# A change to a kernel

A Trainium2 kernel in Tile. Each change is traced through the code before it is run; then its result is given, and at the end why.

## The inputs

From the reference program:

~~~python
D_MODEL = 1024
BATCH = 1
SEQ = 256
DEPTH = 2
GRID_W = 64
CTX_LEN = 256
NA_HEAD_DIM = 64
NA_HEADS = (D_MODEL // 2) // NA_HEAD_DIM
NA_W = NA_HEADS * NA_HEAD_DIM
NA_WIN_R = 8
NA_WIN_C = 16
GDN_HEAD_DIM = 128
GDN_HEADS = (D_MODEL - NA_W) // GDN_HEAD_DIM
GDN_W = GDN_HEADS * GDN_HEAD_DIM
MIX_W = NA_W + GDN_W
GDN_CONV = 5
GDN_CHUNK = 64
ROPE_BASE = 10000.0
D_FF = 4 * D_MODEL
IN_COLS = 3 * NA_W + 4 * GDN_W + 4 * GDN_HEADS
N_MOD = 6
LN_EPS = 1e-5
NORM_EPS = 1e-6
DEEPNORM_ALPHA = (2 * DEPTH) ** 0.25
DEEPNORM_BETA = (8 * DEPTH) ** -0.25
kernel_name = 'hybrid_na_gdn_diffusion_block'
_drawn_inputs = setup_inputs
def setup_inputs(seed: int = 0) -> dict:
    key = jax.random.key(seed)
    ks = jax.random.split(key, 20)
    f32 = jnp.float32
    nrm = lambda k, s: jax.random.normal(k, s, f32)
    x = nrm(ks[0], (BATCH, SEQ, D_MODEL))
    c = nrm(ks[1], (BATCH, D_MODEL))
    ctx = nrm(ks[2], (BATCH, CTX_LEN, D_MODEL))
    c_ctx = nrm(ks[3], (D_MODEL,))
    w_ada = nrm(ks[4], (DEPTH, D_MODEL, N_MOD * D_MODEL)) * (0.5 * D_MODEL ** -0.5)
    b_ada = 0.02 * nrm(ks[5], (DEPTH, N_MOD * D_MODEL))
    w_in = nrm(ks[6], (DEPTH, D_MODEL, IN_COLS)) * D_MODEL ** -0.5
    conv_w = nrm(ks[7], (DEPTH, GDN_CONV, 3 * GDN_W)) * GDN_CONV ** -0.5
    a_log = jnp.log(jax.random.uniform(ks[8], (DEPTH, 2, GDN_HEADS), f32, minval=1.0, maxval=16.0))
    dt = jnp.exp(jax.random.uniform(ks[9], (DEPTH, 2, GDN_HEADS), f32,
                                    minval=math.log(1e-3), maxval=math.log(1e-1)))
    dt_bias = dt + jnp.log(-jnp.expm1(-dt))
    gdn_norm_w = 1.0 + 0.02 * nrm(ks[10], (DEPTH, GDN_HEAD_DIM))
    rpb = 0.02 * nrm(ks[11], (DEPTH, NA_HEADS, 2 * NA_WIN_R - 1, 2 * NA_WIN_C - 1))
    w_out = nrm(ks[12], (DEPTH, MIX_W, D_MODEL)) * (MIX_W ** -0.5 * DEEPNORM_BETA)
    ln1_g = 1.0 + 0.02 * nrm(ks[13], (DEPTH, D_MODEL))
    ln1_b = 0.02 * nrm(ks[14], (DEPTH, D_MODEL))
    w_mlp1 = nrm(ks[15], (DEPTH, D_MODEL, D_FF)) * D_MODEL ** -0.5
    w_mlp2 = nrm(ks[16], (DEPTH, D_FF, D_MODEL)) * (D_FF ** -0.5 * DEEPNORM_BETA)
    ln2_g = 1.0 + 0.02 * nrm(ks[17], (DEPTH, D_MODEL))
    ln2_b = 0.02 * nrm(ks[18], (DEPTH, D_MODEL))
    return {'x': x, 'c': c, 'ctx': ctx, 'c_ctx': c_ctx, 'w_ada': w_ada, 'b_ada': b_ada, 'w_in': w_in,
            'conv_w': conv_w, 'a_log': a_log, 'dt_bias': dt_bias, 'gdn_norm_w': gdn_norm_w, 'rpb': rpb,
            'w_out': w_out, 'ln1_g': ln1_g, 'ln1_b': ln1_b, 'w_mlp1': w_mlp1, 'w_mlp2': w_mlp2,
            'ln2_g': ln2_g, 'ln2_b': ln2_b}
def setup_inputs(seed=0):
    import zlib
    import numpy as np
    out = dict(_drawn_inputs(seed))
    spreads = {}
    factors = {'ctx': 3.495, 'b_ada': 3.369, 'a_log': 4.198, 'gdn_norm_w': 39.977, 'rpb': 200.0}
    for name, (base, spread) in spreads.items():
        noise = np.random.default_rng([zlib.crc32(name.encode()), seed]).standard_normal(out[name].shape)
        drawn = base * np.exp(spread * noise) if base else spread * noise
        out[name] = jnp.asarray(drawn.astype(out[name].dtype))
    for name, factor in factors.items():
        out[name] = (out[name] * factor).astype(out[name].dtype)
    return out
~~~

## The kernel

This version passes the check below. Parts that the changes do not touch are left out, as marked.

~~~python
import math
from contextlib import ExitStack
import numpy as np
import concourse.bass as bass
import concourse.bacc as _bacc
import concourse.tile as _tile
from concourse import mybir
from concourse.bass_utils import run_bass_kernel_spmd as _run
from concourse._compat import with_exitstack
F32 = mybir.dt.float32
F32R = mybir.dt.float32r
I32 = mybir.dt.int32
# ... lines 13 to 16 left out
L = 2
D = 1024
KT = 8
# ... lines 20 to 26 left out
C_ID, C_U, C_L, C_MA, C_MB, C_MC, C_CM, C_COS, C_SIN, C_END = 0, 128, 256, 384, 512, 640, 768, 832, 1088, 1344
# ... lines 28 to 55 left out
def layouts(x, c, ctx, c_ctx, w_ada, b_ada, w_in, conv_w, a_log, dt_bias, gdn_norm_w, rpb, w_out,
# ... lines 57 to 63 left out
    o["xtok"] = f(xt)
    o["xT"] = f(xt.T.reshape(8, 128, 512).transpose(1, 0, 2))
    o["cT"] = f(np.stack([c[0], c_ctx], -1).reshape(8, 128, 2).transpose(1, 0, 2))
    o["w_ada"] = w_ada
# ... lines 68 to 73 stand in the diff
    gq, gk, gv = (w_in[:, :, 1536 + 512 * i:1536 + 512 * (i + 1)] for i in range(3))
    z = w_in[:, :, 3072:3584]
    gd = np.stack([colblk(u, 4) for u in (gk, gq, gv)], 2)
    na = np.stack([colblk(u, 4) for u in (nk, nq)], 2)
    vz = np.stack([colblk(u, 4) for u in (nv, z)], 1)
# ... lines 79 to 85 stand in the diff
    cw = conv_w.reshape(L, 5, 3, 4, 128)[:, :, [1, 0, 2]]
    o["conv_w"] = f(cw.transpose(0, 4, 3, 2, 1)).reshape(L, 128, 60)
    o["ad"] = f(np.concatenate([a_log.reshape(L, 8), dt_bias.reshape(L, 8)], -1))
    o["gnw"] = gdn_norm_w.reshape(L, 128, 1)
    o["lnr"] = f(np.stack([ln1_g, ln1_b, ln2_g, ln2_b], 1))
    o["lnT"] = f(np.stack([ln1_g, ln1_b, ln2_g, ln2_b], 1).reshape(L, 4, 8, 128).transpose(0, 3, 1, 2)).reshape(L, 128, 32)
    rp = np.zeros((L, 8, 15, 127), np.float32)
    rp[..., 48:79] = rpb
# ... lines 94 to 100 stand in the diff
def body(ctx, tc, a, out, dump=None):
    nc = tc.nc
    V, S, G, PE, SP = nc.vector, nc.scalar, nc.gpsimd, nc.tensor, nc.sync
    dump = dump or (lambda name, ap: None)
    P0 = ctx.enter_context(tc.tile_pool(name="P0", bufs=1))
    PP = ctx.enter_context(tc.tile_pool(name="PP", bufs=1, space=PSUM))
    def acc(name):
        return PP.tile([128, 512], F32, name=name, tag="acc", bufs=2)
    def sm(name):
        return PP.tile([128, 512], F32, name=name, tag="g", bufs=3)
    def sn(name):
# ... lines 112 to 118 stand in the diff
    cm = cst[:, C_CM:C_CM + 64]
    cosT = cst[:, C_COS:C_COS + 256].rearrange("p (t d) -> p t d", t=2)
# ... lines 121 to 126 stand in the diff
        y, z = small(shape, "ry"), small(shape, "rz")
        i = small(shape, "ri", I32)
        V.tensor_scalar(i, x.bitcast(I32), 1, None, op0=ALU.logical_shift_right)
        V.tensor_scalar(y.bitcast(I32), i, -1.0, float(0x5F3759DF), op0=ALU.mult, op1=ALU.add)
        for k in range(3):
            V.tensor_tensor(z, y, y, op=ALU.mult)
            V.scalar_tensor_tensor(z, z, -0.5, x, op0=ALU.mult, op1=ALU.mult)
# ... lines 134 to 145 stand in the diff
    def mm3(o, l, r, start, stop):
        PE.matmul(o, l[0], r[0], start=start, stop=False)
        PE.matmul(o, l[0], r[1], start=False, stop=False)
        PE.matmul(o, l[1], r[0], start=False, stop=stop)
    def new_h(pool):
        return (pool.tile([128, KT, NTOK], F32R, name="hhi", tag="hhi"),
                pool.tile([128, KT, NTOK], F32R, name="hlo", tag="hlo"))
    cT = P0.tile([128, 8, 2], F32, name="cT")
    SP.dma_start(cT, a["cT"])
    ct = small([128, 8, 2], "ct")
    S.activation(ct, cT, AF.Tanh, scale=0.5)
    scT = P0.tile([128, 8, 32], F32, name="scT")
    V.memset(scT, 0.0)
# ... lines 159 to 169 stand in the diff
                PE.matmul(st["ps"][32 * g:32 * g + 32, :], scT[:, k, :], tiles[g // 2][:, 512 * (g % 2):512 * (g % 2) + 512],
                          start=(k == 0), stop=(k == 7), tile_position=(0, 32 * g))
# ... lines 172 to 182 stand in the diff
                mods[l] = P0.tile([128, 6, 2, 8], F32, name="mods", tag="mods", bufs=2)
            m = mods[l]
            pv = pt.rearrange("p j (a b s) -> p a b j s", a=2, b=2)
            for s in range(2):
                for i in range(2):
                    V.tensor_copy(m[:, 2 * gr + i, s, :].rearrange("p (b j) -> p b j", b=2), pv[:, i, :, :, s])
# ... lines 189 to 194 stand in the diff
        if l not in lnT:
            lnT[l] = P0.tile([128, 4, 8], F32, name="lnT", tag="lnT", bufs=2)
            SP.dma_start(lnT[l], a["lnT"][l].rearrange("p (a b) -> p a b", a=4))
        A = P0.tile([128, 2, 8], F32, name="mA", tag="mA", bufs=2)
        B = P0.tile([128, 2, 8], F32, name="mB", tag="mB", bufs=2)
        sh, sc = (0, 1) if which == 1 else (3, 4)
        V.tensor_scalar(A, m[:, sc], 1.0, None, op0=ALU.add)
        return A, B, m[:, sh]
    def fuse_cols(A, B, sh, l, ln):
        g = lnT[l][:, 2 * ln].unsqueeze(1).to_broadcast([128, 2, 8])
        b = lnT[l][:, 2 * ln + 1].unsqueeze(1).to_broadcast([128, 2, 8])
        V.tensor_tensor(B, A, b, op=ALU.mult)
        V.tensor_tensor(B, B, sh, op=ALU.add)
        V.tensor_tensor(A, A, g, op=ALU.mult)
    def seg(t):
        return 1 if t < 2 else 0
    def ln(MP, l, which, t, z, cols, h):
        st = small([128, 2, 6], "bst")
        for i in range(2):
            V.bn_stats(st[:, i], z[:, 512 * i:512 * i + 512])
        mv = small([128, 2], "bmv")
        V.bn_aggr(mv, st.rearrange("p a b -> p (a b)"))
        ve = small([128, 1], "ve")
        V.tensor_scalar(ve, mv[:, 1:2], LN_EPS, None, op0=ALU.add)
        rs = small([128, 1], "rs")
        rsq(rs, ve, [128, 1])
        nm = small([128, 1], "nm")
        V.scalar_tensor_tensor(nm, mv[:, 0:1], -1.0, rs, op0=ALU.mult, op1=ALU.mult)
        n = MP.tile([128, 1024], F32, name="lnn", tag="lnn", bufs=2)
        S.activation(n, z, AF.Identity, bias=nm, scale=rs)
        if h is not None:
            A, B = cols
            s = seg(t)
            for i in range(2):
                p = sn("lnp").rearrange("p (j c) -> p j c", j=4)
                for j in range(4):
                    PE.transpose(p[:, j], n[:, 512 * i + 128 * j:512 * i + 128 * j + 128], ident)
                hf = MP.tile([128, 4, 128], F32, name="lnh", tag="lnh", bufs=2)
                for j in range(4):
                    k = 4 * i + j
                    S.activation(hf[:, j], p[:, j], AF.Identity, bias=B[:, s, k:k + 1], scale=A[:, s, k:k + 1])
                dh = h[0][:, 4 * i:4 * i + 4, 128 * t:128 * t + 128]
                dl = h[1][:, 4 * i:4 * i + 4, 128 * t:128 * t + 128]
# ... lines 238 to 271 stand in the diff
        sb = [128, 4, 8]
        y, e, s, s2, po = (small(sb, "sp%d" % i, bufs=1) for i in range(5))
        bc = lambda ap: ap.unsqueeze(1).to_broadcast(sb)
        V.tensor_tensor(y, ptv[:, :, 8:16], bc(ad[:, 1]), op=ALU.add)
        V.scalar_tensor_tensor(e, y, -1.0, y, op0=ALU.mult, op1=ALU.max)
        S.activation(e, e, AF.Exp, scale=-1.0)
        V.tensor_scalar(s, e, 2.0, None, op0=ALU.add)
        V.reciprocal(s, s)
        V.tensor_tensor(s, s, e, op=ALU.mult)
        V.tensor_tensor(s2, s, s, op=ALU.mult)
# ... lines 282 to 285 left out
        V.tensor_tensor(po, po, s, op=ALU.mult)
        V.scalar_tensor_tensor(po, y, 0.0, po, op0=ALU.max, op1=ALU.add)
# ... lines 288 to 310 left out
        kd = P0.tile(sb, F32, name="kd", tag="kd")
        V.tensor_tensor(kd, gt, gc, op=ALU.subtract)
        V.tensor_scalar(kd, kd, 0.0, None, op0=ALU.min)
        S.activation(kd, kd, AF.Exp)
# ... lines 315 to 320 stand in the diff
        def proj_T(w, t0, name):
            ps = acc(name)
            for k in range(KT):
                mm3(ps[:, t0:], (w[0][:, 128 * k:128 * k + 128], w[1][:, 128 * k:128 * k + 128]),
                    (hT[0][:, k, t0:], hT[1][:, k, t0:]), k == 0, k == KT - 1)
            return ps
        def gdn_conv(h, kind):
            b = 3 * h + kind
# ... lines 329 to 347 stand in the diff
            pt = sm("gtr").rearrange("p (t c) -> p t c", t=4)
            for t in range(q0, 4):
                PE.transpose(pt[:, t], ac[:, 128 * t:128 * t + 128], ident)
            return pt, q0
        def gdn_head(h):
            ss = small([128, 2, 4], "gss")
            rs = small([128, 2, 4], "grs")
            tk = {}
            if last:
# ... lines 357 to 369 stand in the diff
                G.tensor_tensor(x_, x_, cosT, op=ALU.mult)
                G.tensor_tensor(x_, x_, ra, op=ALU.add)
            V.tensor_scalar(ss, ss, 4 * NORM_EPS, None, op0=ALU.add)
            rsq(rs, ss, [128, 2, 4])
            V.tensor_scalar(rs[:, 1], rs[:, 1], 128.0 ** -0.5, None, op0=ALU.mult)
            for kind in (0, 1):
                q0 = 2 if last and kind else 0
                x_ = tk[kind][:, q0:]
                V.tensor_tensor(x_, x_, rs[:, kind, q0:].unsqueeze(2).to_broadcast([128, 4 - q0, 128]), op=ALU.mult)
                pb = sm("gtb").rearrange("p (t c) -> p t c", t=4)
                for t in range(q0, 4):
                    PE.transpose(pb[:, t], tk[kind][:, t], ident)
# ... lines 382 to 394 stand in the diff
            for h in range(H):
                PE.matmul(ps[:, h], g[:, t, 4 * d + h:4 * d + h + 1].to_broadcast([128, 128]), mU if d == 0 else mL,
                          start=True, stop=True)
            return ps
# ... lines 399 to 419 left out
        MT = M.tile([128, 32, 32], F32, name="MT", tag="o4", bufs=2)
        Y = M.tile([128, 32, 32], F32, name="Y", tag="o4", bufs=2)
        for b in range(4):
            V.transpose(MT[q4[b]], U[q4[b], :, q4[b]].rearrange("p n i -> p i n"))
# ... lines 424 to 430 stand in the diff
                            Y[:, j:j + 1, 0:j].to_broadcast([128, m, j]), op=ALU.mult)
            V.tensor_tensor(Y[:, j + 1:, 0:j], Y[:, j + 1:, 0:j], tv, op=ALU.subtract)
        for b in range(4):
            V.transpose(XT[q4[b], :, q4[b]].rearrange("p n i -> p i n"), Y.rearrange("p i j -> p j i")[q4[b]])
# ... lines 435 to 471 left out
        vn, on = {}, {}
        done = {t: 0 for t in ts}
        def scan_step(step, d):
# ... lines 475 to 487 left out
            pv = sm("pvn").rearrange("p (h c) -> p h c", h=4)
# ... lines 489 to 513 left out
        def o_stage(t):
# ... lines 515 to 517 left out
            at = []
# ... lines 519 to 541 left out
            sq = tr("osq").rearrange("p (h c) -> p h c", h=4)
# ... lines 543 to 549 left out
        def o_final(t):
            px = sm("pox").rearrange("p (h c) -> p h c", h=4)
            for h in range(H):
                PE.transpose(px[:, h], on[t][:, h], ident)
            of = tr("ofin").rearrange("p (h c) -> p h c", h=4)
            for i in range(2):
                V.tensor_tensor(of[:, 2 * i:2 * i + 2], px[:, 2 * i:2 * i + 2], gzt[i][:, :, 128 * t:128 * t + 128], op=ALU.mult)
            to_mix(of, 4, 4, t)
# ... lines 558 to 584 stand in the diff
            if 1:
                for t in to:
                    lat = t >= 2
                    nkt = 4 if lat else 2
                    po_ = sn("po")[:, :130].rearrange("p (a d) -> p a d", a=2)
                    for a2 in range(2):
                        hs = slice(64 * a2, 64 * a2 + 64)
                        hd = 2 * hp + a2
                        ps = sn("pss")
                        PE.matmul(ps[:, :128 * nkt], nqT[hp][hs, 128 * t:128 * t + 128], nkT[hp][hs, :128 * nkt],
                                  start=True, stop=True)
                        p_ = tr2("p_")
                        nm = small([128, 1], "anm")
# ... lines 598 to 604 stand in the diff
                                                   scalar=mx, op0=ALU.add, op1=ALU.max, accum_out=mx2)
                            V.tensor_scalar(nm, mx2, -1.0, None, op0=ALU.mult)
                            S.activation(p_[:, 256:], p_[:, 256:], AF.Exp, bias=nm)
                        else:
# ... lines 609 to 614 left out
                        V.tensor_copy(pT[:, :128 * nkt], pp[:, :128 * nkt])
                        for kt_ in range(nkt):
                            PE.matmul(po_[:, a2], pT[:, 128 * kt_:128 * kt_ + 128], nv[:, kt_, hd], start=kt_ == 0, stop=kt_ == nkt - 1)
                    rc = small([128, 2, 1], "arc")
# ... lines 619 to 632 stand in the diff
                ps = proj_T(w, t0, "psn")
                dstt = M.tile([128, NTOK], F32, name="nqk", tag="nqk", bufs=4)
                if kind:
                    S.activation(dstt[:, t0:], ps[:, t0:], AF.Copy, scale=0.125)
                    nqT[hp] = dstt
                else:
# ... lines 639 to 656 stand in the diff
            dl = mT[1][:, k0:k0 + nk_, 128 * t:128 * t + 128]
            S.activation(dh, p, AF.Copy)
# ... lines 659 to 665 stand in the diff
    def gate_rows(MP, l, which, segs):
        gr, g0 = (1, 0) if which == 1 else (2, 2)
        G_ = MP.tile([128, 2, 1024], F32, name="grow", tag="grow")
        for s in segs:
            for i in range(2):
                r = 32 * (g0 + i) + s
                p = sm("pgr")
                PE.matmul(p, ident[:, r:r + 1].to_broadcast([128, 128]), adr[l, gr], start=True, stop=True)
                S.activation(G_[:, s, 512 * i:512 * i + 512], p, AF.Copy)
        return G_
    def ln_rows(MP, l, which):
        r = MP.tile([128, 2, 1024], F32, name="lnrow", tag="lnrow")
        for i in range(2):
            SP.dma_start(r[:, i], a["lnr"][l, 2 * (which - 1) + i].rearrange("(o x) -> o x", o=1).to_broadcast([128, 1024]))
        return r
    def z_update(MP, x_, ps, G_, s, half, first):
        tmp = MP.tile([128, 512], F32, name="ztmp", tag="ztmp", bufs=2)
        cs = slice(512 * half, 512 * half + 512)
        V.tensor_tensor(tmp, ps, G_[:, s, cs], op=ALU.mult)
        if first:
# ... lines 686 to 802 stand in the diff
    a = {k: nc.dram_tensor(k, v.shape, F32, kind="ExternalInput").ap() for k, v in arrs.items()}
    o = nc.dram_tensor("out_0_dram", (256, 1024), F32, kind="ExternalOutput").ap()
    with _tile.TileContext(nc) as tc:
# ... lines 806 to 808 left out
~~~

## The check

Each version is built for the chip and then run in the instruction-level simulator with its race detector on. The run must end, and the outputs must be finite and agree with the reference within bounds. A version can fail by a data race, a semaphore race, a deadlock, NaN or inf, wrong values, a read of memory that it has not written, or a refusal by the build. The simulator fills memory that was never written with NaN and refuses most reads of bytes that still belong to an earlier tile. Tile gives a tile its slot at its first write; tiles of one tag take their slots in the order in which the code first writes them, while other ready work may be reordered; a deadlock over slots is found when the kernel is built. The race detector takes semaphore waits and drains, with what follows from them, as order. Queue order serves between TensorE's matmuls and transposes, except in the row-tile case below; on another engine it does not order a compute instruction's write after an earlier compute instruction's read, whatever the distance. It also counts as data races, when nothing orders them, two engines on one PSUM bank and 32-partition quadrant, reads included; two matmuls from different row tiles of one tiling mode into one bank and quadrant; and two Pool instructions in which different Q7 cores both read or both write the same 16 partitions, the cores being counted from each operand's start partition. A wait on an engine's compute instruction covers its earlier compute instructions. Most reads of SBUF or PSUM bytes last written under another tensor's name are refused, padding included.

## Change 1, to the kernel above

~~~diff
--- before.py
+++ after.py
@@ -68,6 +68,9 @@
     ba = np.zeros((L, 3, 4, 32, 512), np.float32)
     ba[:, :, :, 0] = ba[:, :, :, 1] = b_ada.reshape(L, 3, 4, 512)
     o["b_ada"] = ba.reshape(L, 3, 128, 512)
+    b0 = np.zeros((2, 4, 32, 512), np.float32)
+    b0[:, 0:2] = ba[0, 0].reshape(2, 2, 32, 512).transpose(1, 0, 2, 3)
+    o["b_ada0"] = b0.reshape(2, 128, 512)
     def colblk(w, n):
         return w.reshape(L, 8, 128, n, 128).transpose(0, 3, 2, 1, 4)
     nq, nk, nv = (w_in[:, :, 512 * i:512 * (i + 1)] for i in range(3))
@@ -79,7 +82,9 @@
     o["w_gdn"] = f(gd).reshape(L, 12, 128, 1024)
     o["w_na"] = f(na).reshape(L, 8, 128, 1024)
     o["w_vz"] = f(vz).reshape(L, 2, 4, 128, 1024)
-    o["w_ba"] = f(w_in[:, :, 3584:3600].reshape(L, 8, 128, 16).transpose(0, 2, 1, 3)).reshape(L, 128, 128)
+    wb = np.zeros((L, 128, 8, 32), np.float32)
+    wb[..., :16] = w_in[:, :, 3584:3600].reshape(L, 8, 128, 16).transpose(0, 2, 1, 3)
+    o["w_ba"] = wb.reshape(L, 128, 256)
     o["w_out"] = f(w_out.reshape(L, 4, 2, 128, 2, 512).transpose(0, 4, 1, 3, 2, 5)).reshape(L, 2, 4, 128, 1024)
     o["w1"] = f(colblk(w_mlp1, 32)).reshape(L, 32, 128, 1024)
     o["w2"] = f(w_mlp2.reshape(L, 16, 2, 128, 2, 512).transpose(0, 4, 1, 3, 2, 5)).reshape(L, 2, 16, 128, 1024)
@@ -94,7 +99,7 @@
     c64 = np.arange(64)
     rp = rp[..., c64[None, :] - c64[:, None] + 63]
     rp = np.stack([rp[:, :, 5 - j:11 - j] for j in range(2)], 1)
-    o["rpb"] = f(rp.reshape(L, 2, 2, 4, 6, 64, 64).transpose(0, 2, 1, 5, 3, 4, 6)).reshape(L, 2, 128, 24 * 64)
+    o["rpb"] = f(rp.reshape(L, 2, 4, 2, 6, 64, 64).transpose(0, 2, 1, 5, 3, 4, 6)).reshape(L, 4, 128, 12 * 64)
     o["const"] = constants()
     return o
 @with_exitstack
@@ -112,7 +117,6 @@
         return PP.tile([128, 512], F32, name=name, tag="n", bufs=3)
     P_dram = ctx.enter_context(tc.tile_pool(name="PD", bufs=1, space=bass.MemoryType.DRAM))
     cst = P0.tile([128, C_END], F32, name="cst")
-    SP.dma_start(cst, a["const"])
     ident = cst[:, C_ID:C_ID + 128]
     mU, mL = cst[:, C_U:C_U + 128], cst[:, C_L:C_L + 128]
     MA, MB, MC = (cst[:, o:o + 128] for o in (C_MA, C_MB, C_MC))
@@ -121,6 +125,11 @@
     sinT = cst[:, C_SIN:C_SIN + 256].rearrange("p (t d) -> p t d", t=2)
     ones = P0.tile([128, 128], F32, name="ones")
     V.memset(ones, 1.0)
+    sel = P0.tile([128, 16], F32, name="sel")
+    def late_const():
+        V.tensor_tensor(sel, ident[:, 0:16], ident[:, 32:48], op=ALU.add)
+        V.tensor_tensor(sel, sel, ident[:, 64:80], op=ALU.add)
+        V.tensor_tensor(sel, sel, ident[:, 96:112], op=ALU.add)
     def small(shape, name, dt=F32, bufs=3):
         return P0.tile(shape, dt, name=name, tag="sm_" + name, bufs=bufs)
     def rsq(outp, x, shape):
@@ -134,12 +143,13 @@
             V.scalar_tensor_tensor(outp if k == 2 else y, z, 1.5, y, op0=ALU.add, op1=ALU.mult)
     def wraw(src, name="wraw"):
         r = P0.tile([128, 1024], F32, name=name, tag="wraw", bufs=4)
-        SP.dma_start(r, src)
+        if src is not None:
+            SP.dma_start(r, src)
         return r
     def wload(src):
         r = wraw(src)
-        hi = P0.tile([128, 1024], F32R, name="whi", tag="whi", bufs=2)
-        lo = P0.tile([128, 1024], F32R, name="wlo", tag="wlo", bufs=2)
+        hi = P0.tile([128, 1024], F32R, name="whi", tag="whi", bufs=3)
+        lo = P0.tile([128, 1024], F32R, name="wlo", tag="wlo", bufs=3)
         S.activation(hi, r, AF.Copy)
         V.tensor_tensor(lo, r, hi.bitcast(F32), op=ALU.subtract)
         return hi, lo
@@ -159,11 +169,11 @@
     V.scalar_tensor_tensor(ct, ct, 1.0, cT, op0=ALU.add, op1=ALU.mult)
     V.tensor_scalar(scT[:, :, 0:2], ct, 0.5, None, op0=ALU.mult)
     mods, adr = {}, {}
-    def ada_steps(l, gr):
+    def ada_steps(l, gr, bank):
         st = {}
         def step(k):
             if k == 0:
-                st["ps"] = acc("adaps")
+                st["ps"] = bank("adaps")
             tiles = [wraw(a["w_ada"][l, 128 * k:128 * (k + 1), 2048 * gr + 1024 * i:2048 * gr + 1024 * (i + 1)])
                      for i in range(2)]
             for g in range(4):
@@ -172,11 +182,11 @@
             if k == 7:
                 finish()
         def finish():
-            b = P0.tile([128, 512], F32, name="bad", tag="wraw", bufs=4)
-            SP.dma_start(b, a["b_ada"][l, gr])
+            b = wraw(None)
+            SP.dma_start(b[:, :512], a["b_ada"][l, gr])
             r = P0.tile([128, 512], F32, name="adr", tag="adr%d" % (gr if gr else 1))
-            V.tensor_tensor(r, st["ps"], b, op=ALU.add)
-            pt = sm("adat").rearrange("p (j c) -> p j c", j=4)
+            V.tensor_tensor(r, st["ps"], b[:, :512], op=ALU.add)
+            pt = bank("adat").rearrange("p (j c) -> p j c", j=4)
             for j in range(4):
                 PE.transpose(pt[:, j], r[:, 128 * j:128 * j + 128], ident)
             if gr == 0:
@@ -189,6 +199,31 @@
             if gr:
                 adr[l, gr] = r
         return [lambda k=k: step(k) for k in range(8)]
+    def ada_first():
+        m = mods[0] = P0.tile([128, 6, 2, 8], F32, name="mods", tag="mods", bufs=2)
+        for i in range(2):
+            ps = acc("adaps")
+            for k in range(8):
+                r = wraw(None)
+                src = a["w_ada"][0, 128 * k:128 * (k + 1), 0:2048].rearrange("p (m c) -> p m c", m=2)
+                SP.dma_start(r.rearrange("p (m c) -> p m c", m=2), src[:, :, 512 * i:512 * i + 512])
+                for mm in range(2):
+                    g = 2 * (k % 2) + mm
+                    PE.matmul(ps[32 * g:32 * g + 32, :], scT[:, k, :], r[:, 512 * mm:512 * mm + 512],
+                              start=(k < 2), stop=(k >= 6), tile_position=(0, 32 * g))
+            if i == 0:
+                SP.dma_start(cst, a["const"])
+            b = P0.tile([128, 512], F32, name="bad0", tag="adr1")
+            SP.dma_start(b, a["b_ada0"][i])
+            V.tensor_tensor(b, ps, b, op=ALU.add)
+            pt = sn("adat").rearrange("p (j c) -> p j c", j=4)
+            for j in range(4):
+                PE.transpose(pt[:, j], b[:, 128 * j:128 * j + 128], ident)
+            pv = pt.rearrange("p j (q m s) -> p q m j s", q=2, m=2)
+            for s in range(2):
+                d = m[:, 0:2, s, 4 * i:4 * i + 4]
+                V.tensor_copy(d, pv[:, 0, :, :, s])
+                V.tensor_tensor(d, d, pv[:, 1, :, :, s], op=ALU.add)
     lnT = {}
     def mod_cols(l, which):
         m = mods[l]
@@ -238,34 +273,43 @@
                 S.activation(dh, hf, AF.Copy)
                 V.tensor_tensor(dl, hf, dh.bitcast(F32), op=ALU.subtract)
         return n
-    def mixer(l, hT):
+    def start_proj(l, hT, blocks, cols):
+        c0, c1 = cols
+        for b, st in blocks.items():
+            if "ps" not in st:
+                st["ps"] = acc("psg")
+                st["w"] = wload(a["w_gdn"][l, b])
+            w = st["w"]
+            for k in range(KT):
+                mm3(st["ps"][:, c0:c1], (w[0][:, 128 * k:128 * k + 128], w[1][:, 128 * k:128 * k + 128]),
+                    (hT[0][:, k, c0:c1], hT[1][:, k, c0:c1]), k == 0, k == KT - 1)
+    def mixer(l, hT, pre, ctx_m):
         last = l == L - 1
         ts = range(4)
         to = range(2, 4) if last else range(4)
-        M = ctx_m.enter_context(tc.tile_pool(name="mix%d" % l, bufs=1))
+        M = ctx_m.enter_context(tc.tile_pool(name="mix%d" % l, bufs=1, reuse_waits="tile"))
         def tr(name, shape=(128, 512), dt=F32, bufs=None):
-            return M.tile(list(shape), dt, name=name, tag="tr", bufs=8)
+            return M.tile(list(shape), dt, name=name, tag="tr", bufs=6)
         cw = P0.tile([128, 12, 5], F32, name="cw", tag="cw")
         SP.dma_start(cw, a["conv_w"][l].rearrange("p (b k) -> p b k", b=12))
         ad = P0.tile([128, 2, 8], F32, name="ad", tag="ad")
         SP.dma_start(ad, a["ad"][l].rearrange("(o x) -> o x", o=1).to_broadcast([128, 16]).rearrange("p (a b) -> p a b", a=2))
         gnw = P0.tile([128, 1], F32, name="gnw", tag="gnw")
         SP.dma_start(gnw, a["gnw"][l])
-        wba = P0.tile([128, 128], F32, name="wba", tag="wba")
-        SP.dma_start(wba, a["w_ba"][l])
-        wbh = P0.tile([128, 8, 16], F32R, name="wbh", tag="wbh")
-        wbl = P0.tile([128, 8, 16], F32R, name="wbl", tag="wbl")
-        S.activation(wbh.rearrange("p a b -> p (a b)"), wba, AF.Copy)
-        V.tensor_tensor(wbl.rearrange("p a b -> p (a b)"), wba, wbh.rearrange("p a b -> p (a b)").bitcast(F32), op=ALU.subtract)
-        ps = acc("psba")
+        wba = P0.tile([128, 8, 32], F32, name="wba", tag="wba")
+        SP.dma_start(wba.rearrange("p a b -> p (a b)"), a["w_ba"][l])
+        ps = sn("psba")
         for k in range(KT):
-            mm3(ps[:16], (wbh[:, k], wbl[:, k]), (hT[0][:, k], hT[1][:, k]), k == 0, k == KT - 1)
+            g = k % 4
+            for i in range(2):
+                PE.matmul(ps[32 * g:32 * g + 32, :], wba[:, k], hT[i].bitcast(F32)[:, k], start=(k < 4 and i == 0),
+                          stop=(k >= 4 and i == 1), tile_position=(0, 32 * g))
         ba = tr("ba")
-        S.activation(ba[:16], ps[:16], AF.Copy)
+        S.activation(ba, ps, AF.Copy)
         pt = sm("bat")
         ptv = pt[:, :64].rearrange("p (t c) -> p t c", t=4)
         for t in ts:
-            PE.transpose(ptv[:, t], ba[:16, 128 * t:128 * t + 128], ident[:16, :16])
+            PE.matmul(ptv[:, t], ba[:, 128 * t:128 * t + 128], sel, start=True, stop=True)
         beta = P0.tile([128, 4, 8], F32, name="beta", tag="beta")
         S.activation(beta, ptv[:, :, 0:8], AF.Tanh, scale=0.5)
         V.tensor_scalar(beta, beta, 0.5, 0.5, op0=ALU.mult, op1=ALU.add)
@@ -315,6 +359,17 @@
         V.tensor_tensor(kd[:, :, 0:4], kd[:, :, 0:4], beta[:, :, 0:4], op=ALU.mult)
         if l == 0:
             dump("beta", beta), dump("g", g), dump("gc", gc)
+        U = M.tile([128, 32, 128], F32, name="U", tag="U")
+        XT = M.tile([128, 32, 128], F32, name="XT", tag="XT")
+        cnt = [0, 0]
+        cins = U.rearrange("p a b -> p (a b)")[:, :3640].rearrange("p (i s c) -> p i s c", i=7, s=2)
+        for i in range(7):
+            G.memset(cins[:, i, :, 0:2], 0.0)
+            G.memset(cins[:, i, :, 258:260], 0.0)
+        def ar(name):
+            cnt[0] += 1
+            i = cnt[0] % 8
+            return XT[:, 4 * i:4 * i + 4].rearrange("p a b -> p (a b)")
         kqT = [M.tile([128, 2, NTOK], F32, name="kqT%d" % h, tag="kqT%d" % h) for h in range(H)]
         ktok = [M.tile([128, 4, 128], F32, name="ktok%d" % h, tag="ktok%d" % h) for h in range(H)]
         vtok = [M.tile([128, 4, 128], F32, name="vtok%d" % h, tag="vtok%d" % h) for h in range(H)]
@@ -329,19 +384,20 @@
             lat_only = last and kind == 1
             t0 = 256 if lat_only else 0
             sg = 1 if lat_only else 0
-            w = wload(a["w_gdn"][l, b])
-            ps = proj_T(w, t0, "psg")
+            if b in pre:
+                ps = pre[b]["ps"]
+            else:
+                ps = proj_T(wload(a["w_gdn"][l, b]), t0, "psg")
             psv = ps.rearrange("p (s c) -> p s c", s=2)
-            cin = M.tile([128, 2, 260], F32, name="cin", tag="tr", bufs=8)
-            G.memset(cin[:, :, 0:2], 0.0)
-            G.memset(cin[:, :, 258:260], 0.0)
+            cnt[1] += 1
+            cin = cins[:, cnt[1] % 7]
             S.activation(cin[:, sg:, 2:258], psv[:, sg:], AF.Copy)
-            ac = tr("cacc")
+            ac = ar("cacc")
             av = ac.rearrange("p (s c) -> p s c", s=2)[:, sg:]
             S.activation(av, psv[:, sg:], AF.Copy, scale=cw[:, b, 2:3])
             for kk in (0, 1, 3, 4):
                 V.scalar_tensor_tensor(av, cin[:, sg:, kk:kk + 256], cw[:, b, kk:kk + 1], av, op0=ALU.mult, op1=ALU.add)
-            th = tr("cth")
+            th = ar("cth")
             S.activation(th[:, t0:], ac[:, t0:], AF.Tanh, scale=0.5)
             V.scalar_tensor_tensor(ac[:, t0:], th[:, t0:], 1.0, ac[:, t0:], op0=ALU.add, op1=ALU.mult)
             q0 = 2 if lat_only else 0
@@ -357,13 +413,13 @@
                 V.memset(ss, 1.0)
             for kind in (0, 1):
                 pt, q0 = gdn_conv(h, kind)
-                tk[kind] = ktok[h] if kind == 0 else tr("qtok").rearrange("p (t c) -> p t c", t=4)
+                tk[kind] = ktok[h] if kind == 0 else ar("qtok").rearrange("p (t c) -> p t c", t=4)
                 S.activation(tk[kind][:, q0:], pt[:, q0:], AF.Copy)
-                sq = tr("gsq").rearrange("p (t c) -> p t c", t=4)
+                sq = ar("gsq").rearrange("p (t c) -> p t c", t=4)
                 S.activation(sq[:, q0:], pt[:, q0:], AF.Square)
                 V.tensor_reduce(ss[:, kind, q0:], sq[:, q0:], axis=AX.X, op=ALU.add)
                 x_ = tk[kind][:, 2:4]
-                ra = tr("rope")[:, :256].rearrange("p (t c) -> p t c", t=2)
+                ra = ar("rope")[:, :256].rearrange("p (t c) -> p t c", t=2)
                 hv = lambda ap, i: ap.rearrange("p t (a s c) -> p (t a) s c", a=2, s=2)[:, :, i]
                 for i in range(2):
                     G.tensor_tensor(hv(ra, i), hv(x_, 1 - i), hv(sinT, i), op=ALU.mult)
@@ -382,13 +438,25 @@
                 S.activation(kqT[h][:, kind].rearrange("p (t c) -> p t c", t=4)[:, q0:], pb[:, q0:], AF.Copy)
             pt, _ = gdn_conv(h, 2)
             S.activation(vtok[h], pt, AF.Copy, scale=0.5)
+        def tr2(name):
+            return M.tile([128, 512], F32, name=name, tag="tr2", bufs=3)
+        nv = M.tile([128, 4, 8, 65], F32, name="nv", tag="nv")
+        G.memset(nv[:, :, :, 64:65], 1.0)
+        def proj_nv(hp):
+            w = wload(a["w_vz"][l, 0, hp])
+            ps = proj_T(w, 0, "psv")
+            vT = tr2("vT")
+            S.activation(vT, ps, AF.Copy)
+            pv_ = sn("pvt")
+            for t in ts:
+                PE.transpose(pv_[:, 128 * t:128 * t + 128], vT[:, 128 * t:128 * t + 128], ident)
+            S.activation(nv[:, :, 2 * hp:2 * hp + 2, 0:64], pv_.rearrange("p (t a d) -> p t a d", t=4, a=2), AF.Copy)
         for h in range(H):
             gdn_head(h)
+            proj_nv(h)
         if l == 0:
             for h in range(H):
                 dump("kT%d" % h, kqT[h]), dump("v%d" % h, vtok[h]), dump("kt%d" % h, ktok[h])
-        U = M.tile([128, 32, 128], F32, name="U", tag="U")
-        XT = M.tile([128, 32, 128], F32, name="XT", tag="XT")
         G.memset(XT, 0.0)
         def gcrow(t, d):
             ps = sm("gcr").rearrange("p (h c) -> p h c", h=4)
@@ -424,7 +492,7 @@
         S.activation(Y, MT, AF.Copy, scale=-1.0)
         V.memset(Y.rearrange("p a b -> p (a b)")[:, 0:1024:33], 1.0)
         for j in range(1, 31):
-            tm = M.tile([128, 256], F32, name="btmp", tag="tr", bufs=8)
+            tm = M.tile([128, 256], F32, name="btmp", tag="tr", bufs=6)
             m = 31 - j
             tv = tm[:, :m * j].rearrange("p (a b) -> p a b", a=m)
             V.tensor_tensor(tv, MT[:, j + 1:, j:j + 1].to_broadcast([128, m, j]),
@@ -558,27 +626,11 @@
         for step in range(4):
             for d in range(2):
                 scan_step(step, d)
-        def tr2(name):
-            return M.tile([128, 512], F32, name=name, tag="tr2", bufs=3)
-        for stp in extra:
-            stp()
-        del extra[:]
-        nv = M.tile([128, 4, 8, 65], F32, name="nv", tag="nv")
-        G.memset(nv[:, :, :, 64:65], 1.0)
         nqT, nkT = {}, {}
-        for hp in range(4):
-            w = wload(a["w_vz"][l, 0, hp])
-            ps = proj_T(w, 0, "psv")
-            vT = tr2("vT")
-            S.activation(vT, ps, AF.Copy)
-            pv_ = sn("pvt")
-            for t in ts:
-                PE.transpose(pv_[:, 128 * t:128 * t + 128], vT[:, 128 * t:128 * t + 128], ident)
-            S.activation(nv[:, :, 2 * hp:2 * hp + 2, 0:64], pv_.rearrange("p (t a d) -> p t a d", t=4, a=2), AF.Copy)
-        def load_bias(hh):
-            bias = M.tile([128, 24, 64], F32, name="bias", tag="bias")
-            SP.dma_start(bias, a["rpb"][l, hh].rearrange("p (e c) -> p e c", e=24))
-            G.tensor_tensor(bias, bias, cm.unsqueeze(1).to_broadcast([128, 24, 64]), op=ALU.add)
+        def load_bias(hp):
+            bias = M.tile([128, 12, 64], F32, name="bias", tag="bias")
+            SP.dma_start(bias, a["rpb"][l, hp].rearrange("p (e c) -> p e c", e=12))
+            G.tensor_tensor(bias, bias, cm.unsqueeze(1).to_broadcast([128, 12, 64]), op=ALU.add)
             return bias
         obs = {}
         def attend(hp, bias):
@@ -598,7 +650,7 @@
                         if lat:
                             mx, mx2 = small([128, 1], "amx"), small([128, 1], "amx2")
                             V.tensor_reduce(mx, ps[:, 0:256], axis=AX.X, op=ALU.max)
-                            e0 = 6 * (hd % 4) + 2 - 2 * (t - 2)
+                            e0 = 6 * a2 + 2 - 2 * (t - 2)
                             bia = bias[:, e0:e0 + 4, :]
                             V.tensor_tensor_reduce(out=p_[:, 256:].rearrange("p (e c) -> p e c", e=4),
                                                    in0=ps[:, 256:].rearrange("p (e c) -> p e c", e=4), in1=bia, scale=1.0,
@@ -619,14 +671,16 @@
                     V.reciprocal(rc, po_[:, :, 64:65])
                     ob = obs[hp, t] = M.tile([128, 2, 64], F32, name="ob", tag="ob", bufs=16)
                     V.tensor_tensor(ob, po_[:, :, 0:64], rc.to_broadcast([128, 2, 64]), op=ALU.mult)
-        def att_final(t):
-            px = sn("pxo").rearrange("p (h c) -> p h c", h=4)
-            for hp in range(4):
-                PE.transpose(px[:, hp], obs[hp, t].rearrange("p a d -> p (a d)"), ident)
-            to_mix(px, 0, 4, t)
-        for hp in range(4):
-            if hp % 2 == 0:
-                bias = load_bias(hp // 2)
+        def att_final(hp):
+            px = sn("pxo")
+            for t in to:
+                PE.transpose(px[:, 128 * t:128 * t + 128], obs[hp, t].rearrange("p a d -> p (a d)"), ident)
+            dh, dl = mT[0][:, hp, c_o:], mT[1][:, hp, c_o:]
+            S.activation(dh, px[:, c_o:], AF.Copy)
+            V.tensor_tensor(dl, px[:, c_o:], dh.bitcast(F32), op=ALU.subtract)
+        c_o = 256 if last else 0
+        def pair(hp):
+            bias = load_bias(hp)
             for kind in (0, 1):
                 w = wload(a["w_na"][l, 2 * hp + kind])
                 t0 = 256 if (last and kind) else 0
@@ -639,18 +693,23 @@
                     V.tensor_copy(dstt, ps)
                     nkT[hp] = dstt
             attend(hp, bias)
-        gz, gzt = {}, {}
+        gzt = {}
+        def proj_z(h):
+            if h % 2 == 0:
+                gzt[h // 2] = M.tile([128, 2, 512], F32, name="gz", tag="o4", bufs=2)
+            w = wload(a["w_vz"][l, 1, h])
+            ps = proj_T(w, c_o, "psz")
+            th = tr("zth")
+            S.activation(th[:, c_o:], ps[:, c_o:], AF.Tanh, scale=0.5)
+            gz = gzt[h // 2][:, h % 2]
+            V.scalar_tensor_tensor(gz[:, c_o:], th[:, c_o:], 1.0, ps[:, c_o:], op0=ALU.add, op1=ALU.mult)
+            G.tensor_scalar(gz[:, c_o:], gz[:, c_o:], gnw, 0.5, op0=ALU.mult, op1=ALU.mult)
+        pair(0)
+        pair(1)
         for h in range(H):
-            if h % 2 == 0:
-                gzt[h // 2] = gz["t"] = M.tile([128, 2, 512], F32, name="gz", tag="o4", bufs=2)
-            w = wload(a["w_vz"][l, 1, h])
-            t0 = 256 if last else 0
-            ps = proj_T(w, t0, "psz")
-            th = tr("zth")
-            S.activation(th[:, t0:], ps[:, t0:], AF.Tanh, scale=0.5)
-            gz[h] = gz["t"][:, h % 2]
-            V.scalar_tensor_tensor(gz[h][:, t0:], th[:, t0:], 1.0, ps[:, t0:], op0=ALU.add, op1=ALU.mult)
-            G.tensor_scalar(gz[h][:, t0:], gz[h][:, t0:], gnw, 0.5, op0=ALU.mult, op1=ALU.mult)
+            proj_z(h)
+        pair(2)
+        pair(3)
         mT = new_h(P0)
         def to_mix(p, k0, nk_, t):
             dh = mT[0][:, k0:k0 + nk_, 128 * t:128 * t + 128]
@@ -659,7 +718,11 @@
             V.tensor_tensor(dl, p, dh.bitcast(F32), op=ALU.subtract)
         for t in to:
             o_final(t)
-            att_final(t)
+        for hp in range(4):
+            att_final(hp)
+        for gr in (1, 2):
+            for stp in ada_steps(l, gr, sm):
+                stp()
         if l == 0:
             dump("mT", mT[0].bitcast(F32)), dump("mTl", mT[1].bitcast(F32))
         return mT
@@ -686,117 +749,140 @@
             V.scalar_tensor_tensor(x_[:, cs], x_[:, cs], ALPHA, tmp, op0=ALU.mult, op1=ALU.add)
         else:
             V.tensor_tensor(x_[:, cs], x_[:, cs], tmp, op=ALU.add)
-    def tok_mm(srcs, half, kmap, tt, sink, alt):
+    def tok_mm(src, half, order, kmap, tt, sink, alt):
         pss = {}
         for i, t in enumerate(tt):
             two = (i >= 2) if len(tt) == 4 else half
             pss[t] = alt("pst2") if two else acc("pst2")
-        n = len(srcs)
-        for kp in range(n):
-            w = wload(srcs[kp])
+        n = len(order)
+        for i, kp in enumerate(order):
+            w = wload(src(half, kp))
             for k2 in range(2):
-                k = 2 * kp + k2
                 for t in tt:
                     ws = slice(512 * k2, 512 * k2 + 512)
-                    mm3(pss[t], kmap(k, t), (w[0][:, ws], w[1][:, ws]), k == 0, k == 2 * n - 1)
+                    mm3(pss[t], kmap(2 * kp + k2, t), (w[0][:, ws], w[1][:, ws]), i + k2 == 0, i == n - 1 and k2 == 1)
         for t in tt:
-            sink(t, pss[t])
-    extra = []
-    for stp in ada_steps(0, 0):
-        stp()
-    with ExitStack() as ctx_m:
-        hT = new_h(P0)
-        A, B, sh = mod_cols(0, 1)
-        with tc.tile_pool(name="xin", bufs=1) as XP:
-            for k in range(KT):
-                xk = XP.tile([128, 512], F32, name="xk", tag="xk", bufs=4)
-                SP.dma_start(xk, a["xT"][:, k])
-                for s in range(2):
-                    cs = slice(256, 512) if s == 0 else slice(0, 256)
-                    V.tensor_scalar(xk[:, cs], xk[:, cs], A[:, s, k:k + 1], sh[:, s, k:k + 1], op0=ALU.mult, op1=ALU.add)
-                S.activation(hT[0][:, k], xk, AF.Copy)
-                V.tensor_tensor(hT[1][:, k], xk, hT[0][:, k].bitcast(F32), op=ALU.subtract)
-        dump("h0", hT[0].bitcast(F32))
-        for gr in (1, 2):
-            extra += ada_steps(0, gr)
-        mT = mixer(0, hT)
+            sink(t, half, pss[t])
+    ada_first()
+    late_const()
+    hT = new_h(P0)
+    A, B, sh = mod_cols(0, 1)
+    with tc.tile_pool(name="xin", bufs=1) as XP:
+        for k in range(KT):
+            xk = XP.tile([128, 512], F32, name="xk", tag="xk", bufs=8)
+            SP.dma_start(xk, a["xT"][:, k])
+            for s in range(2):
+                cs = slice(256, 512) if s == 0 else slice(0, 256)
+                V.tensor_scalar(xk[:, cs], xk[:, cs], A[:, s, k:k + 1], sh[:, s, k:k + 1], op0=ALU.mult, op1=ALU.add)
+            S.activation(hT[0][:, k], xk, AF.Copy)
+            V.tensor_tensor(hT[1][:, k], xk, hT[0][:, k].bitcast(F32), op=ALU.subtract)
+    dump("h0", hT[0].bitcast(F32))
+    pre = {}
     x1d = P_dram.tile([256, 1024], F32, name="x1d")
     for l in range(L):
+        with ExitStack() as ctx_m:
+            mT = mixer(l, hT, pre, ctx_m)
         last = l == L - 1
         to = range(2, 4) if last else range(4)
+        groups = ([2], [3]) if last else ([0, 1], [2, 3])
         segs = (0,) if last else (0, 1)
-        hTn = None
-        with tc.tile_pool(name="mlp%d" % l, bufs=1) as MP:
+        t0 = 256 if last else 0
+        width = 512 - t0
+        nb, nq_ = 8, 4
+        with tc.tile_pool(name="mlp%d" % l, bufs=1, reuse_waits="tile") as MP:
             xr = {}
             for t in to:
                 xr[t] = MP.tile([128, 1024], F32, name="x%d" % t, tag="x%d" % t)
                 SP.dma_start(xr[t], a["xtok"][128 * t:128 * t + 128] if l == 0 else x1d[128 * (t - 2):128 * (t - 1)])
-            G_ = gate_rows(MP, l, 1, segs)
-            for half in range(2):
-                tok_mm([a["w_out"][l, half, kp] for kp in range(4)], half,
-                       lambda k, t: (mT[0][:, k, 128 * t:128 * t + 128], mT[1][:, k, 128 * t:128 * t + 128]), to,
-                       lambda t, ps: z_update(MP, xr[t], ps, G_, 1 if t < 2 else 0, half, True), sm)
+            G1 = gate_rows(MP, l, 1, segs)
+            rows = ln_rows(MP, l, 1)
             A, B, sh = mod_cols(l, 2)
             fuse_cols(A, B, sh, l, 0)
             h2 = new_h(MP)
-            rows = ln_rows(MP, l, 1)
-            for t in to:
+            def ln1(t):
                 n = ln(MP, l, 1, t, xr[t], (A, B), h2)
                 G.tensor_tensor(xr[t], n, rows[:, 0], op=ALU.mult)
                 G.tensor_tensor(xr[t], xr[t], rows[:, 1], op=ALU.add)
+            at = {}
+            def mlp1(b, key, c0, c1):
+                w = wload(a["w1"][l, b])
+                ps = sm("pm1")
+                for k in range(KT):
+                    mm3(ps[:, c0:c1], (w[0][:, 128 * k:128 * k + 128], w[1][:, 128 * k:128 * k + 128]),
+                        (h2[0][:, k, c0:c1], h2[1][:, k, c0:c1]), k == 0, k == KT - 1)
+                if key not in at:
+                    at[key] = (MP.tile([128, width], F32R, name="ah", tag="ah", bufs=nb),
+                               MP.tile([128, width], F32R, name="al", tag="al", bufs=nb))
+                r = MP.tile([128, 512], F32, name="mr", tag="mr", bufs=3)
+                S.activation(r[:, c0:c1], ps[:, c0:c1], AF.Relu)
+                V.tensor_tensor(r[:, c0:c1], r[:, c0:c1], r[:, c0:c1], op=ALU.mult)
+                ah, al = (x[:, c0 - t0:c1 - t0] for x in at[key])
+                S.activation(ah, r[:, c0:c1], AF.Copy)
+                V.tensor_tensor(al, r[:, c0:c1], ah.bitcast(F32), op=ALU.subtract)
+            def zu1(t, half, ps):
+                z_update(MP, xr[t], ps, G1, 1 if t < 2 else 0, half, True)
+            def mk(k, t):
+                return mT[0][:, k, 128 * t:128 * t + 128], mT[1][:, k, 128 * t:128 * t + 128]
+            npre = 0 if last else 4
+            for gi, grp in enumerate(groups):
+                for half in range(2):
+                    tok_mm(lambda h_, kp: a["w_out"][l, h_, kp], half, (2, 3, 0, 1), mk, grp, zu1, sm)
+                if gi == 1:
+                    for b in range(npre):
+                        mlp1(b, b, 0, 256)
+                for t in grp:
+                    ln1(t)
+            for b in range(npre):
+                mlp1(b, b, 256, 512)
             if l == 0:
                 dump("x1_2", xr[2]), dump("h2", h2[0].bitcast(F32))
-            G_ = gate_rows(MP, l, 2, segs)
-            if not last:
-                for gr in range(3):
-                    extra += ada_steps(l + 1, gr)
-            t0 = 256 if last else 0
-            nq_ = 2 if last else 4
-            nb = 32 // nq_
-            nstep = 0
+            G2 = gate_rows(MP, l, 2, segs)
+            extra = [] if last else ada_steps(l + 1, 0, acc)
+            rows2 = ln_rows(MP, l, 2)
+            def ln2(t):
+                n = ln(MP, l, 2, t, xr[t], None if last else (A2, B2), hTn)
+                if last:
+                    for i in range(2):
+                        cs = slice(512 * i, 512 * i + 512)
+                        V.tensor_tensor(xr[t][:, cs], n[:, cs], rows2[:, 0, cs], op=ALU.mult)
+                        V.tensor_tensor(xr[t][:, cs], xr[t][:, cs], rows2[:, 1, cs], op=ALU.add)
+                        SP.dma_start(out[128 * (t - 2):128 * (t - 1), cs], xr[t][:, cs])
+                elif t >= 2:
+                    G.tensor_tensor(xr[t], n, rows2[:, 0], op=ALU.mult)
+                    G.tensor_tensor(xr[t], xr[t], rows2[:, 1], op=ALU.add)
+                    SP.dma_start(x1d[128 * (t - 2):128 * (t - 1)], xr[t])
             for qd in range(nq_):
-                at = {}
-                for b in range(nb):
-                    w = wload(a["w1"][l, nb * qd + b])
-                    ps = sm("pm1")
-                    for k in range(KT):
-                        mm3(ps[:, t0:], (w[0][:, 128 * k:128 * k + 128], w[1][:, 128 * k:128 * k + 128]),
-                            (h2[0][:, k, t0:], h2[1][:, k, t0:]), k == 0, k == KT - 1)
-                    r = MP.tile([128, 512], F32, name="mr", tag="mr", bufs=3)
-                    S.activation(r[:, t0:], ps[:, t0:], AF.Relu)
-                    V.tensor_tensor(r[:, t0:], r[:, t0:], r[:, t0:], op=ALU.mult)
-                    w_ = 512 - t0
-                    ah = MP.tile([128, w_], F32R, name="ah", tag="ah", bufs=nb)
-                    al = MP.tile([128, w_], F32R, name="al", tag="al", bufs=nb)
-                    S.activation(ah, r[:, t0:], AF.Copy)
-                    V.tensor_tensor(al, r[:, t0:], ah.bitcast(F32), op=ALU.subtract)
-                    at[b] = (ah, al)
-                    if extra:
+                for b in range(npre if qd == 0 else 0, nb):
+                    mlp1(nb * qd + b, (qd, b) if qd else b, t0, 512)
+                    if extra and qd == 1:
                         extra.pop(0)()
                 def kmap(k, t):
                     o = 128 * t - t0
-                    return at[k][0][:, o:o + 128], at[k][1][:, o:o + 128]
-                for half in range(2):
-                    tok_mm([a["w2"][l, half, nb // 2 * qd + kp] for kp in range(nb // 2)], half, kmap, to,
-                           lambda t, ps: z_update(MP, xr[t], ps, G_, 1 if t < 2 else 0, half, qd == 0), sn)
-            for stp in extra:
-                stp()
-            del extra[:]
-            rows = ln_rows(MP, l, 2)
-            if not last:
-                A, B, sh = mod_cols(l + 1, 1)
-                fuse_cols(A, B, sh, l, 1)
-                hTn = new_h(P0)
-            for t in to:
-                n = ln(MP, l, 2, t, xr[t], None if last else (A, B), hTn)
-                if last or t >= 2:
-                    G.tensor_tensor(xr[t], n, rows[:, 0], op=ALU.mult)
-                    G.tensor_tensor(xr[t], xr[t], rows[:, 1], op=ALU.add)
-                    SP.dma_start(out[128 * (t - 2):128 * (t - 1)] if last else x1d[128 * (t - 2):128 * (t - 1)], xr[t])
-        if not last:
-            dump("h1", hTn[0].bitcast(F32))
-            with ExitStack() as ctx_m:
-                mT = mixer(l + 1, hTn)
+                    x = at[(qd, k) if qd else k]
+                    return x[0][:, o:o + 128], x[1][:, o:o + 128]
+                def zu2(t, half, ps):
+                    z_update(MP, xr[t], ps, G2, 1 if t < 2 else 0, half, qd == 0)
+                src = lambda h_, kp: a["w2"][l, h_, nb // 2 * qd + kp]
+                if qd < nq_ - 1:
+                    for half in range(2):
+                        tok_mm(src, half, range(nb // 2), kmap, to, zu2, sn)
+                else:
+                    hTn = None
+                    if not last:
+                        A2, B2, sh = mod_cols(l + 1, 1)
+                        fuse_cols(A2, B2, sh, l, 1)
+                        hTn = new_h(P0)
+                    pre = {} if last else {0: {}, 2: {}}
+                    for gi, grp in enumerate(groups):
+                        for half in range(2):
+                            tok_mm(src, half, range(nb // 2), kmap, grp, zu2, sn)
+                        if gi == 1 and not last:
+                            start_proj(l + 1, hTn, pre, (0, 256))
+                        for t in grp:
+                            ln2(t)
+                    if not last:
+                        start_proj(l + 1, hTn, pre, (256, 512))
+        hT = hTn
 def kernel(**inputs):
     arrs = layouts(**inputs)
     nc = _bacc.Bacc("TRN2", target_bir_lowering=False, num_devices=1)
~~~

### Trace

1. Hunks in order.
- `layouts`: new `b_ada0`; `w_ba` padded to 32 columns; `rpb` per head pair.
- The `cst` DMA moves; new `sel`.
- `wraw(None)`; `whi`/`wlo` bufs 2→3.
- `ada_steps` takes its PSUM tag; new `ada_first` (`acc`, `sn`, `adr1`).
- `start_proj` fills `acc` tiles in two column halves; `tr` 8→6; `reuse_waits="tile"`.
- `psba`: fp32, four column tiles, `sn`, folded by `sel`.
- Conv scratch inside `U` (7 slices) and `XT` (8 slices); `proj_nv` moves up.
- `load_bias`, `e0`, `att_final`, `pair`, `proj_z` reshaped or reordered; gate groups at the mixer's end.
- `tok_mm` takes `order`; MLP in token groups, `nb` 8 in both layers.

2. Is `cst` read before its moved load? The matmuls of `i = 0` use `scT` and `r` only. `SP.dma_start(cst, ...)` precedes the first `PE.transpose(..., ident)`, and `late_const()` follows `ada_first()`. The load needs nothing that needs `ident`.

3. `ada_first`. `g = 2*(k%2) + mm`: k=0 starts quadrants 0 and 1, k=1 starts 2 and 3, k=4 adds to 0 and 1, k=6 and 7 stop. The Trainium skill, "PSUM — Partial Sum Buffer", states that a starting matmul clears bits only in the quadrants it writes, so the four groups are independent. `ba[0,0]` is indexed `2m + half`; the transpose gives `b0[i, m]`, and rows 2 and 3 stay zero, so the bias enters once. `pv[:, q, :, :, s]` is [p, m, j], feature `512i + 128j + p`, landing at index `4i + j` of `m[:, 0:2, s]`. Each VectorE instruction has one PSUM input. The single `adr1` slot passes from `i = 0` to `i = 1` after four transposes.

4. `psba`. k=0..3 with i=0 start quadrants 0..3; k=4..7 add; all 128 partitions are written, rows 16..31 of each quadrant with zeros from `wb`. `S.activation(ba, ps, AF.Copy)` therefore reads written data only. `sel[p, c]` is 1 for p = c, 32+c, 64+c, 96+c, so `ba.T @ sel` sums the four partial results. The four matmuls into `ptv` each start and stop; clearing bits leaves earlier data. Both operands are F32 after `bitcast(F32)`, and hi plus lo restores the value.

5. `start_proj`: does the second start spoil columns 0:256? That group stopped at k=7 and receives no later matmul; the start for 256:512 clears bits, not data. Columns 0:256 of `hTn` come from `ln2(0)`, `ln2(1)` in group 0; 256:512 from group 1, before the second call. Blocks 0 and 2 are kinds 0 and 2, never `lat_only`.

6. Slots held by `pre`. Both `acc` slots are taken after the half-0 `pst2` tiles have been read by `zu2`. Until `gdn_head(0)` nothing asks for `acc`: `ln` and `psba` use `sn`, `bat` uses `sm`. Kind 0 frees one slot with its two ScalarE reads, b=1 takes it, kind 2 frees the other. Two of three `whi` slots stay live across `ln2`, which loads no weights. The cycle does not form.

7. Scratch rings. Head 0 calls `ar` for cacc 1, cth 2, gsq 3, rope 4, cacc 5, cth 6, qtok 7, gsq 0, rope 1, then cacc 2, cth 3. `qtok` is last read by the `gtb` transposes, before kind 2 allocates, so no live slice is reissued; later heads repeat the same distances. `cins` spans 7×2×260 = 3640 of 4096 columns. The pads 0:2 and 258:260 are zeroed once per layer and `cin[:, sg:, 2:258]` never covers them. With `lat_only`, writes and reads both begin at `t0`, `sg` or `q0`. The slices belong to tiles `U` and `XT`, so the names match and Tile orders the accesses; `G.memset(XT, 0.0)` follows them. All Pool operands start at partition 0, so the same core serves the same 16 partitions.

8. Bias. The stacked array is [L, j, 8, 6, 64, 64]; the new reshape gives head `2hp + a2`, free order (a2, e, c). For a2=1, t=2, `e0 = 8` reads 8:12; for a2=0, t=3, it reads 0:4. Both lie within 12 and name head `hd`.

9. `mT` shares the single `hhi`/`hlo` slot with `hT`. Its first write, in `o_final`, comes after `pair(3)`, the last reader of `hT`. `att_final(hp)` writes `mT[:, hp, c_o:]`, the bytes that `mk` reads for t in `to`; its VectorE read of `px` depends on `dh`, which orders it after ScalarE on that bank. All 16 `ob` tiles fit `bufs=16`.

10. `tr` at six. Printed users (`ba`, `btmp`, `zth`, `ofin`) are short-lived. How many `tr` tiles the scan and `o_stage` keep live is decided in lines that are left out.

11. MLP. Order (2,3,0,1) starts at i=0, k2=0 and stops at i=3, k2=1, covering k=0..7. `mlp1(b, b, 0, 256)` needs `ln1(0)`, `ln1(1)`, done in group 0; the 256:512 pass completes tiles 0..3, and qd=0 adds 4..7, eight of eight slots. Layer 1: `w2` index `4qd + kp` reaches 15, `w1` 31. `extra` runs eight steps in qd=1 and finishes at b=7 with `adat` in the second `acc` slot, before that quarter's `tok_mm`. Its `adr1` write follows the reads for `G1`. `G2` and `rows2` are written after the last readers of `G1` and `rows`. Groups 1 and 2 of `mods` are filled before `mod_cols(l, 2)`.

12. Space in layer 0's MLP, per partition. `MP`: 16+8+8+32+8+4+4+6+32 = 118 KiB = 120,832 B. `P0` printed: `cst` 5,376, `ones` 512, `sel` 64, `wraw` 16,384, `whi`/`wlo` 24,576, `hhi`/`hlo` 32,768, `cT`/`ct`/`scT` 1,280, `adr` 4,096, `mods`/`lnT`/`mA`/`mB` 1,280, `cw`/`ad`/`gnw`/`wba` about 1,376, `beta`/`kd`/`sp` 896, other small tags about 1,700: about 90,300 B. The sum is near 211,100 B. The Trainium skill, "SBUF — State Buffer", gives about 208 KiB usable, about 212,800 B. About 1,700 B remain for the gate tiles in left-out lines; the printed ones of that kind take 128 B each. In the mixer `P0` grows by 7,744 B while `tr` and `bias` shrink by 7,168 B, a net 576 B on a total that cannot be formed.

13. Weighing. No printed line yields a certain fault. Possible ones, both met at build: a slot deadlock from six `tr` slots, resting on unseen lines, and an SBUF overflow, where the printed sum fits narrowly. The riskiest new access is the ScalarE read of `pre[b]["ps"]` after two starts in one bank; it is closed by `k == KT - 1` ending the first half before the second begins. The version is expected to pass.

Verdict before the run: it passes the check (chance of passing: 62 in 100).

### Result

The version passed the check.

## Why change 1 passed

A near version deadlocked:

~~~text
DeadlockException: Deadlock detected!
Tile gss_7738 (needed by I-7740, InstMemset from kernel.py::413) is waiting for a slot of tag 'sm_gss' of pool 'P0' (bufs=3); all of that tag's slots are held by gss_7155, gss_7308, gss_7523.
Tile pst2_4614 (needed by I-4626, InstMatmult from kernel.py::157) is waiting for a slot of tag 'acc' of pool 'PP' (bufs=2); all of that tag's slots are held by adaps_4466, pst2_4613.
Tile whi_4709 (needed by I-4711, InstActivation from kernel.py::153) is waiting for a slot of tag 'whi' (without tag= or offset=, a tile's tag is its name) of pool 'P0' (bufs=3); all of that tag's slots are held by whi_4619, whi_4649, whi_4679.
[cut]
~~~

From that version to this one:

~~~diff
--- before.py
+++ after.py
@@ -855,5 +855,5 @@
                 for b in range(npre if qd == 0 else 0, nb):
                     mlp1(nb * qd + b, (qd, b) if qd else b, t0, 512)
-                    if extra:
+                    if extra and qd == 1:
                         extra.pop(0)()
                 def kmap(k, t):
~~~

The narrowest place is the `acc` tag, `bufs=2`. In layer 0, `tok_mm` over four token tiles takes `acc("pst2")` for i=0 and 1 and holds both through all weight loads of a half, so both slots must be free. `ada_steps(l + 1, 0, acc)` holds `adaps` from k=0 until `finish()` at k=7.

With `if extra:` the steps start in qd=0, where `range(npre if qd == 0 else 0, nb)` runs b=4..7: only k=0..3. `adaps` stays live, as the message shows: `pst2_4614` waits while `adaps_4466` and `pst2_4613` hold both slots. The matmuls into `pst2_4614` read every `w2` load of that half, so three `whi` tiles stay held and `whi_4709`, likely the fourth `w2` load, waits. Steps k=4..7 load through `wraw`, whose tiles are first written in code order, behind `w2` loads that need `whi`. `adaps` never finishes. The `sm_gss` wait is likely a consequence.

The rule comes from the check and the message: a tile keeps its slot until its last access, and the build finds the cycle, so no program exists. The counts come from the code. `if extra and qd == 1:` puts all eight steps in b=0..7 of one quarter, so `adaps` and `adat` need nothing from that quarter's `tok_mm`. The kernel before the change popped its 24 steps eight per quarter, one whole group in each of the first three quarters of layer 0's MLP. On a chip: not run.

The trace in hindsight. Step 11 decided it: eight steps in qd=1, ending at b=7 before that quarter's `tok_mm`. Step 12 miscounts the mixer: the old `tr` slots had to hold `cin`, 2×260×4 = 2,080 B, so by the printed tiles `tr` and `bias` shrink by 4,352 + 3,072 = 7,424 B, not 7,168 B, a net growth of 320 B, not 576 B. Step 10 leaves `osq` out of the printed users of `tr`. Step 13 named the read of `pre[b]["ps"]` as the riskiest place, whereas the near version broke on the `acc` slots of step 11. Left-out lines carried step 6 ("nothing asks for `acc`"), step 7 (Pool operands and later users of `U`), step 10 and step 12; step 12 also guessed about 1,700 B of small tags, and its sum recounts to 211,140 B. The pass settles both open doubts for the build: six `tr` slots suffice, and SBUF fits.

To carry over. When steps of a long PSUM accumulation are interleaved into a loop and a change shortens that loop's first trip range, count whether the accumulation finishes before the next code that needs every slot of its tag at once.
